# A change to a kernel

A Trainium2 kernel in Tile. Each change is traced through the code before it is run; then its result is given, and at the end why.

## The inputs

From the reference program:

~~~python
D_MODEL = 1024
BATCH = 1
SEQ = 512
DEPTH = 2
HEAD_DIM = 64
GRID_W = 64
Q_BLOCK = 128
EPS = 1e-6
NEG_BIG = -1e30
F_MIN = 1e-6
A_HEADS = 6
A_KV_HEADS = 2
ROPE_THETA = 10000.0
B_HEADS = 4
B_KEY_DIM = 64
B_CHUNK = 64
C_HEADS = 6
C_KV_HEADS = 2
C_BRANCHES = ((128, 1), (512, 4), (2048, 16))
D_FF = 2816
CONV_W = 3
A_W = A_HEADS * HEAD_DIM
B_W = B_HEADS * HEAD_DIM
B_K = B_HEADS * B_KEY_DIM
C_W = C_HEADS * HEAD_DIM
MIX_W = A_W + B_W + C_W
SPLITS = (A_W, A_KV_HEADS * HEAD_DIM, A_KV_HEADS * HEAD_DIM,
          B_K, B_K, B_K, B_W, B_W,
          C_W, C_KV_HEADS * HEAD_DIM, C_KV_HEADS * HEAD_DIM)
IN_W = sum(SPLITS)
kernel_name = "hybrid_parallel_rope_hgrn2_dilated_encoder"
_drawn_inputs = setup_inputs
def setup_inputs(seed: int = 0) -> dict:
    key = jax.random.key(seed)
    ks = jax.random.split(key, 20)
    nrm = lambda k, shape, s: jax.random.normal(k, shape, jnp.float32) * s
    return {
        "x": nrm(ks[0], (BATCH, SEQ, D_MODEL), 1.0),
        "c": nrm(ks[1], (BATCH, D_MODEL), 1.0),
        "w_ada": nrm(ks[2], (DEPTH, D_MODEL, 6 * D_MODEL), D_MODEL ** -0.5),
        "b_ada": nrm(ks[3], (DEPTH, 6 * D_MODEL), 0.01),
        "norm_g": 1.0 + nrm(ks[4], (DEPTH, 2, D_MODEL), 0.01),
        "w_in": nrm(ks[5], (DEPTH, D_MODEL, IN_W), D_MODEL ** -0.5),
        "a_q_norm": 1.0 + nrm(ks[6], (DEPTH, HEAD_DIM), 0.01),
        "a_k_norm": 1.0 + nrm(ks[7], (DEPTH, HEAD_DIM), 0.01),
        "b_lb": nrm(ks[8], (2, DEPTH, B_K), 0.5),
        "b_out_norm": 1.0 + nrm(ks[9], (DEPTH, HEAD_DIM), 0.01),
        "c_q_norm": 1.0 + nrm(ks[10], (DEPTH, HEAD_DIM), 0.01),
        "c_k_norm": 1.0 + nrm(ks[11], (DEPTH, HEAD_DIM), 0.01),
        "w_out": nrm(ks[12], (DEPTH, MIX_W, D_MODEL), MIX_W ** -0.5),
        "w_up": nrm(ks[13], (DEPTH, D_MODEL, 2 * D_FF), D_MODEL ** -0.5),
        "conv_w": nrm(ks[14], (DEPTH, CONV_W, 2 * D_FF), CONV_W ** -0.5),
        "conv_b": nrm(ks[15], (DEPTH, 2 * D_FF), 0.01),
        "w_down": nrm(ks[16], (DEPTH, D_FF, D_MODEL), D_FF ** -0.5),
    }
def setup_inputs(seed=0):
    import zlib
    import numpy as np
    out = dict(_drawn_inputs(seed))
    spreads = {}
    factors = {'norm_g': 4.774,
     'a_q_norm': 8.0,
     'a_k_norm': 8.0,
     'b_out_norm': 8.0,
     'c_q_norm': 8.0,
     'c_k_norm': 8.0,
     'conv_b': 7.222}
    for name, (base, spread) in spreads.items():
        noise = np.random.default_rng([zlib.crc32(name.encode()), seed]).standard_normal(out[name].shape)
        drawn = base * np.exp(spread * noise) if base else spread * noise
        out[name] = __import__('jax').numpy.asarray(drawn.astype(out[name].dtype))
    for name, factor in factors.items():
        out[name] = (out[name] * factor).astype(out[name].dtype)
    return out
~~~

## The kernel

This version passes the check below. Parts that the changes do not touch are left out, as marked.

~~~python
from contextlib import ExitStack
import numpy as np
import concourse.bass as bass
import concourse.tile as tile
from concourse import mybir
from concourse.masks import make_identity
from concourse._compat import with_exitstack
F32 = mybir.dt.float32
F32R = mybir.dt.float32r
BF16 = mybir.dt.bfloat16
U8 = mybir.dt.uint8
AF = mybir.ActivationFunctionType
ALU = mybir.AluOpType
AX = mybir.AxisListType
PSUM = bass.MemoryType.PSUM
P = 128
L = 2
D = 1024
KT = 8
S = 512
TT = 4
HD = 64
EPS = 1e-6
F_MIN = 1e-6
BIG = 1e30
DFF = 2816
NFF = DFF // P
LEVELS = (128, 64, 32, 16)
BASE = 8
def _cols(a):
    a = a.reshape(a.shape[:-1] + (-1, P))
    return np.moveaxis(a, -1, 0)
def _fm(w, cols):
    k = w.shape[0] // P
    out = np.stack([w[:, c] for c in cols])
    return out.reshape(len(cols), k, P, P).transpose(0, 2, 1, 3).reshape(len(cols), P, k * P)
def _tm(w, cols):
    out = np.stack([w[:, c] for c in cols])
    nb = len(cols)
    return out.reshape(nb, 4, 2, P, 512).transpose(0, 1, 3, 2, 4).reshape(nb, 4, P, 1024)
def _consts():
    half = HD // 2
# ... lines 43 to 55 left out
    mult = (d <= 64).astype(np.int64) + ((d <= 256) & (d % 4 == 0)) + ((d <= 1024) & (d % 16 == 0))
# ... lines 57 to 61 left out
    same = s // BASE == tk // BASE
# ... lines 63 to 71 left out
    return dict(rope=rope, alibi=alibi, masks=masks, rst=rst, blk=blk, role=role)
def _arrange(i):
# ... lines 74 to 97 left out
    o["gains"] = np.stack([np.stack([np.concatenate([np.tile(f[a][l], 6), np.tile(f[b][l], 2)])
                                     for a, b in (("a_q_norm", "a_k_norm"), ("c_q_norm", "c_k_norm"))]) for l in range(L)])
    o["lb"] = f["b_lb"].reshape(2, L, 4, 64).transpose(0, 3, 1, 2).reshape(P, L, 4)
    o["gout"] = np.tile(f["b_out_norm"].T, (2, 1))
    o.update(_consts())
    return {k: np.ascontiguousarray(v) for k, v in o.items()}
def interleave(procs, seq=None, log=None):
    live = {n: [0.0, g, sp] for n, (g, sp) in procs.items()}
    seq = iter(seq or "")
    while live:
        want = next(seq, None)
        names = sorted(live, key=lambda n: (n != want, live[n][0]))
        for n in names:
            e = live[n]
            try:
                c = next(e[1])
            except StopIteration:
                del live[n]
                break
            if c is not None:
                if log is not None:
                    log.append(n)
                e[0] += c / e[2]
                break
        else:
            raise RuntimeError("every process waits")
LOG = [[], []]
K = dict(
    speed=[(1.0, 1.0, 1.0, 0.3), (1.0, 1.0, 1.0, 0.3)],
    order=["a v c f0 q0 f1 g0 f2 q1 f3 g1", "a v c f0 q0 f1 g0 f2 q1 f3 g1"],
    seq=[None, None],
    tq0=["mm mm sc sc"] * 2, tv=["hg hg tp tp"] * 2, tq1=["mm mm hg hg"] * 2,
    side0=[1, 1, 1, 1, 1, 1, 1, 1], lside=3,
    wpri=1000, wpri0=1, xq=(), raw=3, ada=2, pb=4, hd=3, he=4, nx=0,
)
@with_exitstack
def trunk(ctx: ExitStack, tc: tile.TileContext, a, out):
    nc = tc.nc
    V, A, G, T = nc.vector, nc.scalar, nc.gpsimd, nc.tensor
    cp = ctx.enter_context(tc.tile_pool(name="cp", bufs=1))
    wp = ctx.enter_context(tc.tile_pool(name="wp", bufs=2))
    hp = ctx.enter_context(tc.tile_pool(name="hp", bufs=1))
    ps = ctx.enter_context(tc.tile_pool(name="ps", bufs=1, space=PSUM))
    def psum(tag):
        return ps.tile([P, 512], F32, tag=tag, bufs=2, name="ps_" + tag)
    def const(name, shape, src, eng=nc.scalar):
        t = cp.tile(shape, F32, name=name)
        eng.dma_start(out=t, in_=src)
        return t
    csb = const("csb", [P, D], a["c"].broadcast_to([P, D]))
    xs = []
    for k in range(KT):
        t = hp.tile([P, S], F32, tag="x", bufs=8, name="x")
        (nc.scalar if k in K["xq"] else nc.sync).dma_start(out=t, in_=a["x"][k])
        xs.append(t)
    b_ada = const("b_ada", [P, L, 48], a["b_ada"], nc.sync)
    norm_g = const("norm_g", [P, L, 2, KT], a["norm_g"], nc.sync)
    last_silu = A.activation(out=csb, in_=csb, func=AF.Silu)
    ones = cp.tile([P, P], F32, name="ones")
    G.memset(ones, 1.0)
    epsc = cp.tile([P, 1], F32, name="epsc")
    G.memset(epsc, EPS)
    wpri = [K["wpri0"]]
    def wload(src, n):
        with tc.high_priority(offset=wpri[0]):
            return wload_(src, n)
    def wload_(src, n):
        raw = wp.tile([P, 1024], F32, tag="raw", bufs=K["raw"], name="raw")
        nc.sync.dma_start(out=raw[:, :n], in_=src)
        hi = wp.tile([P, 1024], F32R, tag="whi", bufs=2, name="whi")
        A.copy(out=hi[:, :n], in_=raw[:, :n])
        lo = wp.tile([P, 1024], F32R, tag="wlo", bufs=2, name="wlo")
        V.tensor_tensor(out=lo[:, :n], in0=raw[:, :n], in1=hi[:, :n].bitcast(F32), op=ALU.subtract)
        return hi, lo
    def dense_fm(acc, src, rhs, k0=0, n=None):
        have = len(rhs)
        n = n or have
        for k0 in range(k0, have, 8):
            nk = min(8, have - k0)
            hi, lo = wload(src[:, k0 * P:(k0 + nk) * P], nk * P)
            for k in range(nk):
                sl = slice(k * P, (k + 1) * P)
                rh, rl = rhs[k0 + k]
                first, last = k0 + k == 0, k0 + k == n - 1
                T.matmul(acc, hi[:, sl], rh, start=first, stop=False)
                T.matmul(acc, hi[:, sl], rl, start=False, stop=False)
                T.matmul(acc, lo[:, sl], rh, start=False, stop=last)
            yield 0.65 * nk
    def dense_tm(accs, src, lhs):
        for c in range(4):
            hi, lo = wload(src[c], 1024)
            for k in range(2):
                kt = 2 * c + k
                lh, ll = lhs[kt]
                wh, wl = hi[:, k * 512:(k + 1) * 512], lo[:, k * 512:(k + 1) * 512]
                for t in range(TT):
                    sl = slice(t * P, (t + 1) * P)
                    T.matmul(accs[t], lh[:, sl], wh, start=kt == 0, stop=False)
                    T.matmul(accs[t], ll[:, sl], wh, start=False, stop=False)
                    T.matmul(accs[t], lh[:, sl], wl, start=False, stop=kt == KT - 1)
            yield 5.2
    def split(x, hi, lo):
        A.copy(out=hi, in_=x)
        V.tensor_tensor(out=lo, in0=x, in1=hi.bitcast(F32), op=ALU.subtract)
    modc = [cp.tile([P, 48], F32, name=f"modc{l}") for l in range(L)]
    def ada(l, j, side=False, w=None, after=None):
        if w is None:
            w = wp.tile([P, D], F32, tag="ada", bufs=K["ada"], name="adaw")
        nc.sync.dma_start(out=w, in_=a["w_ada"][l, j])
        col = modc[l][:, j:j + 1]
        if side:
            G.tensor_tensor(out=w, in0=w, in1=csb, op=ALU.mult)
            with tc.issue_after(after.ins) if after else ExitStack():
                A.activation(out=w, in_=w, func=AF.Copy, accum_out=col)
            G.tensor_tensor(out=col, in0=col, in1=b_ada[:, l, j:j + 1], op=ALU.add)
        else:
            V.tensor_tensor_reduce(out=w, in0=w, in1=csb, scale=1.0, scalar=b_ada[:, l, j:j + 1], op0=ALU.mult, op1=ALU.add,
                                   accum_out=col)
    def hpair():
        hi = hp.tile([P, S], F32R, tag="h", bufs=16, name="h_hi")
        lo = hp.tile([P, S], F32R, tag="h", bufs=16, name="h_lo")
        return hi, lo
    def inv_rms(dst, src, n):
        A.activation(out=dst, in_=src, func=AF.Ln, scale=1.0 / n, bias=epsc[:, 0:1])
        return A.activation(out=dst, in_=dst, func=AF.Exp, scale=-0.5)
    class Norm:
        def __init__(self, new, l, which, both=False):
            self.new, self.l, self.w, self.n, self.both = new, l, which, 0, both
            self.ga = cp.tile([P, KT], F32, tag="ga", name="ga")
            self.acc = None
        def total(self, sq, start, stop):
            if self.acc is None:
                self.acc = psum("tp")
            T.matmul(self.acc, ones, sq, start=start, stop=stop)
        def square(self, x):
            sq = self.new("sq", 3)
            if self.n % 2 and self.both:
                V.tensor_tensor(out=sq, in0=x, in1=x, op=ALU.mult)
            else:
                A.activation(out=sq, in_=x, func=AF.Square)
            if self.n == 0:
                self.ssq = sq
            elif self.n < KT - 1:
                V.tensor_tensor(out=sq, in0=self.ssq, in1=sq, op=ALU.add)
                self.ssq = sq
            else:
                self.total(self.ssq, True, False)
                self.total(sq, False, True)
            self.n += 1
        def rms(self, after=None):
            self.rb = self.new("rb", 1)
            if after is None:
                inv_rms(self.rb, self.acc, D)
                return
            with tc.issue_after(after.ins):
                pre = A.preload_act_table_set("natural_log_exp_and_others")
            with tc.issue_after(pre.ins):
                return inv_rms(self.rb, self.acc, D)
        def gains(self, k0, k1):
            sc = modc[self.l][:, 24 * self.w + 8:24 * self.w + 16]
            V.scalar_tensor_tensor(out=self.ga[:, k0:k1], in0=sc[:, k0:k1], scalar=1.0, in1=norm_g[:, self.l, self.w, k0:k1],
                                   op0=ALU.add, op1=ALU.mult)
        def scaled(self, k, z, x):
            G.tensor_scalar(out=z, in0=x, scalar1=self.ga[:, k:k + 1], scalar2=1.0, op0=ALU.mult, op1=ALU.mult)
        def finish(self, k, z):
            sh = modc[self.l][:, 24 * self.w + k:24 * self.w + k + 1]
            hi, lo = hpair()
            self.last = A.activation(out=hi, in_=z, func=AF.Identity, bias=sh)
            V.scalar_tensor_tensor(out=lo, in0=z, scalar=sh, in1=hi.bitcast(F32), op0=ALU.add, op1=ALU.subtract)
            return hi, lo
    def late(name, shape, dt=F32):
        return cp.tile(shape, dt, name=name)
    conv = late("conv", [P, L, NFF, 2, 4])
    rope = late("rope", [P, 2, TT, HD])
    blk = late("blk", [P, P])
    role = late("role", [P, 2])
# ... lines 274 to 277 left out
    rst = late("rst", [P, S], BF16)
    masks = late("masks", [P, 6, TT, P], U8)
    lbe, lb, lbc, sm = (late(n, [P, L, 4]) for n in ("lbe", "lb", "lbc", "sm"))
    lbm, lbs, cum = (late(n, [P, 4]) for n in ("lbm", "lbs", "cum"))
    def constants(mf, rf, after):
        mf = mf[:, 0:6 * P].rearrange("p (n s) -> p n s", s=P)
        with tc.issue_after(after.ins):
# ... lines 285 to 287 left out
        V.tensor_copy(out=rst, in_=rf)
        V.tensor_copy(out=masks, in_=mf.unsqueeze(2).broadcast_to([P, 6, TT, P]))
        V.tensor_tensor(out=lbm, in0=lbr[:, 0], in1=lbr[:, 1], op=ALU.max)
        for l in range(L):
            V.tensor_tensor(out=lbe[:, l], in0=lbr[:, l], in1=lbm, op=ALU.subtract)
        A.activation(out=lbe, in_=lbe, func=AF.Exp)
        V.tensor_tensor(out=lbs, in0=lbe[:, 0], in1=lbe[:, 1], op=ALU.add)
        V.reciprocal(out=lbs, in_=lbs)
        V.tensor_tensor(out=sm, in0=lbe, in1=lbs.unsqueeze(1).broadcast_to([P, L, 4]), op=ALU.mult)
        V.tensor_copy(out=cum, in_=sm[:, 0])
        V.tensor_tensor(out=lb[:, 0], in0=cum, in1=sm[:, 0], op=ALU.subtract)
# ... lines 299 to 301 left out
        V.tensor_scalar(out=lbc, in0=lb, scalar1=-1.0, scalar2=1.0, op0=ALU.mult, op1=ALU.add)
    hs = []
    for l in range(L):
        xd = a["x"] if l == 0 else xdram
        with tc.tile_pool(name=f"mix{l}", bufs=1) as mp:
            vst = mp.tile([P, TT, 4, 2, HD], F32R, name="vst")
            bi = mp.tile([P, TT, 4, HD], F32, name="bi")
            sgs, fs, qs, done = {}, {}, {}, set()
            os_ = []
            def w(tag, bufs=1, dt=F32, n=512):
                return mp.tile([P, n], dt, tag=tag, bufs=bufs, name=tag)
            def need(*keys):
                while not all(k in done for k in keys):
                    yield None
            def sigmoid(dst, src):
                A.activation(out=dst, in_=src, func=AF.Exp, scale=-1.0)
                A.activation(out=dst, in_=dst, func=AF.Ln, bias=1.0)
                A.activation(out=dst, in_=dst, func=AF.Exp, scale=-1.0)
            tags = dict(sq=("p", K["pb"]), rb=("hqq", 1))
            nm_ = Norm(lambda tag, bufs: w(*tags[tag]), 0, 0, both=True) if l == 0 else None
            def first():
                nm = nm_
                for k in range(KT):
                    nm.square(xs[k])
                rms = nm.rms(last_silu)
                os_.extend(hp.tile([P, S], F32, tag="x", bufs=8, name="o") for _ in range(KT))
                room = []
                for k in range(2 * KT):
                    r = k % 6
                    room.append(None if r < 2 else mp.tile([P, D], F32, tag=("pth", "ptl")[r % 2], bufs=2, name="adaw"))
                for k in range(KT):
                    ada(0, 8 + k, w=room[2 * k])
                    ada(0, k, side=K["side0"][k], w=room[2 * k + 1], after=rms)
                    nm.gains(k, k + 1)
                    z = w("hE", K["he"])
                    V.scalar_tensor_tensor(out=z, in0=xs[k], scalar=nm.ga[:, k:k + 1], in1=nm.rb, op0=ALU.mult, op1=ALU.mult)
                    hs.append(nm.finish(k, z))
                    yield
            def proj_f(h):
                acc = psum("mm")
                yield from dense_fm(acc, a["w_inf"][l, h], hs)
                f = w("hf", 2)
                sigmoid(f, acc)
                V.tensor_scalar(out=f, in0=f, scalar1=lbc[:, l, h:h + 1], scalar2=lb[:, l, h:h + 1], op0=ALU.mult, op1=ALU.add)
                V.tensor_scalar(out=f, in0=f, scalar1=F_MIN, scalar2=None, op0=ALU.max)
                fs[h] = f
                done.add(f"f{h}")
            def proj_q(i):
                acc = psum("mm")
                yield from dense_fm(acc, a["w_inf"][l, 4 + i], hs)
                for j in range(2):
                    q = w("hq", 2)
                    A.copy(out=q[0:64], in_=acc[64 * j:64 * j + 64])
                    A.copy(out=q[64:128], in_=acc[64 * j:64 * j + 64])
                    qs[2 * i + j] = q
                done.add(f"q{i}")
            def proj_g(i):
                acc = psum("mm")
                yield from dense_fm(acc, a["w_inf"][l, 6 + i], hs)
                sg = w("sg", 2)
                sigmoid(sg, acc)
                V.scalar_tensor_tensor(out=sg, in0=sg, scalar=gout[:, l:l + 1], in1=acc, op0=ALU.mult, op1=ALU.mult)
                sgs[i] = sg
                done.add(f"g{i}")
            def proj_v():
                accs = [psum(g) for g in K['tv'][l].split()]
                yield from dense_tm(accs, a["w_int"][l, 0], hs)
                for t in range(TT):
                    src = accs[t][:, 0:256].rearrange("p (h d) -> p h d", d=HD)
                    A.copy(out=vst[:, t, :, 0, :], in_=src)
                    V.tensor_tensor(out=vst[:, t, :, 1, :], in0=src, in1=vst[:, t, :, 0, :].bitcast(F32), op=ALU.subtract)
                    A.copy(out=bi[:, t], in_=accs[t][:, 256:512].rearrange("p (h d) -> p h d", d=HD))
                done.add("v")
            def proj_qk(m, xgs):
                accs = [psum(g) for g in (K['tq0'], K['tq1'])[m][l].split()]
                yield from dense_tm(accs, a["w_int"][l, 1 + m], hs)
                gq = w("gq")
                nc.scalar.dma_start(out=gq, in_=a["gains"][l, m:m + 1, :].broadcast_to([P, 512]))
                G.tensor_scalar(out=gq[:, 0:384], in0=gq[:, 0:384], scalar1=(0.125, -0.125)[m], scalar2=1.0,
                                op0=ALU.mult, op1=ALU.mult)
                v3 = lambda z: z.rearrange("p (h d) -> p h d", d=HD)
                v5 = lambda z: z.rearrange("p (h g s d) -> p h g s d", g=2, s=2, d=16)
                sss, mine = [], []
                for t in range(TT):
                    acc = accs[t]
                    xg = os_[5 * m + t] if t < 3 else w("qxg")
                    V.tensor_tensor(out=xg, in0=acc, in1=gq, op=ALU.mult)
                    sq = w("p", K['pb'])
                    A.activation(out=sq, in_=acc, func=AF.Square)
                    ss = mp.tile([P, 8], F32, tag="qss", bufs=4, name="qss")
                    V.tensor_reduce(out=ss, in_=v3(sq), axis=AX.X, op=ALU.add)
                    sss.append(ss)
                    mine.append(xg)
                    yield 0.5
                for t in range(TT):
                    ss, xg = sss[t], mine[t]
                    rs = mp.tile([P, 3, 8], F32, tag="qrs", bufs=2, name="qrs")
                    r_, v_, u_ = rs[:, 0], rs[:, 1], rs[:, 2]
                    inv_rms(r_, ss, HD)
                    V.tensor_scalar(out=v_, in0=ss, scalar1=1.0 / HD, scalar2=EPS, op0=ALU.mult, op1=ALU.add)
                    V.tensor_tensor(out=u_, in0=r_, in1=r_, op=ALU.mult)
                    V.tensor_tensor(out=u_, in0=u_, in1=v_, op=ALU.mult)
                    V.tensor_scalar(out=u_, in0=u_, scalar1=-0.5, scalar2=1.5, op0=ALU.mult, op1=ALU.add)
                    V.tensor_tensor(out=r_, in0=r_, in1=u_, op=ALU.mult)
                    if m == 0:
                        t1 = w("p", K['pb'])
                        t2 = w("p", K['pb'])
                        G.tensor_tensor(out=v3(t1), in0=v3(xg), in1=rope[:, 0, t].unsqueeze(1).broadcast_to([P, 8, HD]), op=ALU.mult)
                        sn = rope[:, 1, t].rearrange("p (g s d) -> p g s d", s=2, d=16)
                        for g in range(2):
                            G.tensor_tensor(out=v5(t2)[:, :, g], in0=v5(xg)[:, :, g, ::-1, :],
                                            in1=sn[:, g].unsqueeze(1).broadcast_to([P, 8, 2, 16]), op=ALU.mult)
                        V.tensor_tensor(out=xg, in0=t1, in1=t2, op=ALU.add)
                    V.tensor_tensor(out=v3(xg), in0=v3(xg), in1=r_.unsqueeze(2).broadcast_to([P, 8, HD]), op=ALU.mult)
                    xgs.append(xg)
                    yield 0.5
                done.add(f"qk{m}")
            def stack(g, xgs, stacks):
                grp = mp.tile([P, 5, S], F32R, tag="qkT", bufs=2, name="qkT")
                stacks[g] = grp
                for t in range(TT):
                    xg = xgs[t]
                    qv = xg[:, 192 * g:192 * g + 192].rearrange("p (h d) -> p h d", d=HD)
                    kv = xg[:, 384 + 64 * g:448 + 64 * g]
                    kb = kv.unsqueeze(1).broadcast_to([P, 2, HD])
                    st = mp.tile([P, 5, 2, HD], F32R, tag="qkst", bufs=2, name="qkst")
                    A.copy(out=st[:, 0:3, 0], in_=qv)
                    V.tensor_tensor(out=st[:, 0:3, 1], in0=qv, in1=st[:, 0:3, 0].bitcast(F32), op=ALU.subtract)
                    A.copy(out=st[:, 3], in_=kb)
                    V.tensor_tensor(out=st[:, 4], in0=kb, in1=st[:, 3].bitcast(F32), op=ALU.subtract)
                    sl = slice(t * P, (t + 1) * P)
                    fl = lambda n: st[:, n].rearrange("p c d -> p (c d)").bitcast(F32)
                    tp = psum("tp")
                    for n in range(4):
                        T.transpose(tp[:, n * P:(n + 1) * P], fl(n), ident)
                    A.copy(out=grp[:, 0:4, sl], in_=tp.rearrange("p (n q) -> p n q", q=P))
                    tp = psum("tp")
                    T.transpose(tp[:, 0:P], fl(4), ident)
                    A.copy(out=grp[:, 4, sl], in_=tp[:, 0:P])
                    yield 1.5
            def attend(m, h, stacks):
# ... lines 443 to 448 left out
                for t in range(TT):
                    sl = slice(t * P, (t + 1) * P)
                    if t % 2 == 0:
                        pth = mp.tile([P, TT, 2 * P], F32R, tag="pth", bufs=2, name="pth")
                        ptl = mp.tile([P, TT, 2 * P], F32R, tag="ptl", bufs=2, name="ptl")
# ... lines 454 to 456 left out
                    mx = mp.tile([P, 4], F32, tag="mx", bufs=4, name="mx")
# ... lines 458 to 483 left out
                tmp = mp.tile([64, S], F32, tag="p", bufs=K['pb'], name="avt")
# ... lines 485 to 488 left out
            def hgrn(h):
# ... lines 490 to 550 left out
                dc = mp.tile([P, 4], F32, tag="hdc", bufs=1, name="hdc")
# ... lines 552 to 568 left out
                st = mp.tile([P, TT, HD], F32, tag="hst", bufs=1, name="hst")
# ... lines 570 to 589 left out
            def hgrn_out(i):
                o = os_[3 + i]
                sq = w("hE", K['he'])
                A.activation(out=sq, in_=o, func=AF.Square)
                acc = psum("hg")
                T.matmul(acc, blk, sq, start=True, stop=True)
                inv_rms(sq, acc, HD)
                V.tensor_tensor(out=sq, in0=sq, in1=sgs[i], op=ALU.mult)
                V.tensor_tensor(out=o, in0=o, in1=sq, op=ALU.mult)
                yield 3.0
            def b_side():
                for i in range(2):
                    yield from need(f"q{i}")
                    for j in range(2):
                        yield from need(f"f{2 * i + j}")
                        yield from hgrn(2 * i + j)
                    yield from need(f"g{i}")
                    yield from hgrn_out(i)
                done.add("b")
            xgA, xgC, stA, stC = [], [], {}, {}
            def a_side():
                yield from need("qk0")
                yield from stack(0, xgA, stA)
                yield from stack(1, xgA, stA)
                yield from need("v")
                for h in range(3):
                    yield from attend(0, h, stA)
                yield from need("qk1")
                yield from stack(0, xgC, stC)
                for h in range(3, 6):
                    yield from attend(0, h, stA)
                done.add("a")
                yield from stack(1, xgC, stC)
                for h in range(6):
                    yield from attend(1, h, stC)
            ms, waccs = [], []
            def dense():
                jobs = dict(f0=proj_f(0), f1=proj_f(1), f2=proj_f(2), f3=proj_f(3), q0=proj_q(0), q1=proj_q(1), g0=proj_g(0),
                            g1=proj_g(1), v=proj_v(), a=proj_qk(0, xgA), c=proj_qk(1, xgC))
                order = K['order'][l].split()
                if l == 0:
                    nf = first()
                    head = [jobs[n] for n in order[:2]]
                    for c in range(4):
                        next(nf)
                        next(nf)
                        if c == 1:
                            constants(w("tab", 2, n=896), w("hkT"), nm_.last)
                        for g in head:
                            yield next(g)
                    wpri[0] = K["wpri"]
                for n in order:
                    g = jobs[n]
                    yield from g
                yield from need("a", "b")
                for k in range(5):
                    ms.append(hpair())
                    split(os_[k], *ms[k])
                for f in range(4):
                    acc = psum(("mm", "hg")[f // 2])
                    waccs.append(acc)
                    yield from dense_fm(acc, a["w_out"][l, f], ms, n=8)
            def late_ada():
                if l == 0:
                    yield from need("v")
                    for n, j in enumerate(list(range(16, 24)) + list(range(32, 40)) + list(range(24, 32))):
                        ada(0, j, side=K["lside"] and n % K["lside"] == 1)
                        yield 1.2
            if l > 0:
                os_.extend(hp.tile([P, S], F32, tag="x", bufs=8, name="o") for _ in range(KT))
            sp = K["speed"][l]
            interleave(dict(d=(dense(), sp[0]), b=(b_side(), sp[1]), a=(a_side(), sp[2]), m=(late_ada(), sp[3])), K["seq"][l], LOG[l])
            for k in range(5, KT):
                ms.append(hpair())
                split(os_[k], *ms[k])
        with tc.tile_pool(name=f"nrmb{l}", bufs=1) as np_:
            new = lambda tag, bufs: np_.tile([P, S], F32, tag=tag, bufs=bufs, name=tag)
            nm = Norm(new, l, 1)
            nm.gains(0, KT)
            xs, zs = [], []
            for k in range(KT):
                t = hp.tile([P, S], F32, tag="x", bufs=8, name="x")
                nc.scalar.dma_start(out=t, in_=xd[k])
                if k < 4:
                    acc = waccs[k]
                    for _ in dense_fm(acc, a["w_out"][l, k], ms, k0=5, n=8):
                        pass
                else:
                    acc = psum(("mm", "sc")[k // 2 % 2])
                    for _ in dense_fm(acc, a["w_out"][l, k], ms):
                        pass
                V.scalar_tensor_tensor(out=t, in0=acc, scalar=modc[l][:, 16 + k:17 + k], in1=t, op0=ALU.mult, op1=ALU.add)
                xs.append(t)
                nm.square(t)
                zs.append(new("xg", KT))
                nm.scaled(k, zs[k], t)
            nm.rms()
            hs = []
            for k in range(KT):
                V.tensor_tensor(out=zs[k], in0=zs[k], in1=nm.rb, op=ALU.mult)
                hs.append(nm.finish(k, zs[k]))
        adas = []
        if l == 0:
            adas += [(0, j) for j in range(40, 48)]
        if l + 1 < L:
            adas += [(l + 1, j) for j in list(range(8, 16)) + list(range(8)) + list(range(16, 48))]
        total, traced = len(adas), 0
        with tc.tile_pool(name=f"ffn{l}", bufs=1) as fp:
            acts = []
            def conv_u(acc, i, j):
                wv = lambda n: conv[:, l, i, j, n:n + 1]
                u = fp.tile([P, S], F32, tag=f"u{j}", bufs=2, name="u")
                A.activation(out=u, in_=acc, func=AF.Identity, scale=wv(1), bias=wv(3))
                V.scalar_tensor_tensor(out=u[:, 1:S], in0=acc[:, 0:S - 1], scalar=wv(0), in1=u[:, 1:S], op0=ALU.mult, op1=ALU.add)
                V.scalar_tensor_tensor(out=u[:, 0:S - 1], in0=acc[:, 1:S], scalar=wv(2), in1=u[:, 0:S - 1], op0=ALU.mult, op1=ALU.add)
                return u
            for i in range(NFF):
                us = []
                for j in range(2):
                    acc = psum(("mm", "sc")[i % 2])
                    for _ in dense_fm(acc, a["w_up"][l, 2 * i + j], hs):
                        pass
                    us.append(conv_u(acc, i, j))
                last_silu = A.activation(out=us[0], in_=us[0], func=AF.Silu)
                G.tensor_tensor(out=us[0], in0=us[0], in1=us[1], op=ALU.mult)
                hi = fp.tile([P, S], F32R, tag="ahi", bufs=NFF, name="ahi")
                lo = fp.tile([P, S], F32R, tag="alo", bufs=NFF, name="alo")
                split(us[0], hi, lo)
                acts.append((hi, lo))
                while adas and total - len(adas) < total * (i + 1) * 2 / (3 * NFF):
                    ada(*adas.pop(0))
            with tc.tile_pool(name=f"nrma{l}", bufs=1) as np_:
                if l + 1 < L:
                    xdram = nc.dram_tensor(f"xd{l}", (KT, P, S), F32, kind="Internal").ap()
                    new = lambda tag, bufs: np_.tile([P, S], F32, tag=tag, bufs=bufs, name=tag)
                    nm = Norm(new, l + 1, 0)
                    hs, zs = [], []
                for k in range(KT):
                    acc = psum("mm")
                    for _ in dense_fm(acc, a["w_down"][l, k], acts):
                        if adas:
                            ada(*adas.pop(0))
                    V.scalar_tensor_tensor(out=xs[k], in0=acc, scalar=modc[l][:, 40 + k:41 + k], in1=xs[k], op0=ALU.mult, op1=ALU.add)
                    if l == L - 1:
                        nc.scalar.dma_start(out=out[k], in_=xs[k])
                    else:
                        nc.scalar.dma_start(out=xdram[k], in_=xs[k])
                        nm.square(xs[k])
                        if not k:
                            nm.gains(0, KT)
                        zs.append(hp.tile([P, S], F32, tag="h", bufs=16, name="xg"))
                        nm.scaled(k, zs[k], xs[k])
                while adas:
                    ada(*adas.pop(0))
                if l + 1 < L:
                    nm.rms(last_silu)
                    for k in range(KT):
                        z = new("z", 2)
                        V.tensor_tensor(out=z, in0=zs[k], in1=nm.rb, op=ALU.mult)
                        hs.append(nm.finish(k, z))
def build(nc, arrays):
    args = {}
    for name, v in arrays.items():
        args[name] = nc.dram_tensor(f"in_{name}", v.shape, mybir.dt.from_np(v.dtype), kind="ExternalInput").ap()
    out = nc.dram_tensor("out_0", (KT, P, S), F32, kind="ExternalOutput").ap()
    with tile.TileContext(nc) as tc:
        trunk(tc, args, out)
def kernel(**inputs):
    import concourse.bacc as bacc
    from concourse.bass_utils import run_bass_kernel_spmd as run
    nc = bacc.Bacc("TRN2", target_bir_lowering=False, num_devices=1)
    arrays = _arrange(inputs)
    build(nc, arrays)
    r = run(nc, [{f"in_{k}": v for k, v in arrays.items()}], core_ids=[0])
    y = np.asarray(r.results[0]["out_0"])
    return np.ascontiguousarray(y.transpose(2, 0, 1).reshape(1, S, D))
~~~

## The check

Each version is built for the chip and then run in the instruction-level simulator with its race detector on. The run must end, and the outputs must be finite and agree with the reference within bounds. A version can fail by a data race, a semaphore race, a deadlock, NaN or inf, wrong values, a read of memory that it has not written, or a refusal by the build. The simulator fills memory that was never written with NaN and refuses most reads of bytes that still belong to an earlier tile. Tile gives a tile its slot at its first write; tiles of one tag take their slots in the order in which the code first writes them, while other ready work may be reordered; a deadlock over slots is found when the kernel is built.

## Change 1, to the kernel above

~~~diff
--- before.py
+++ after.py
@@ -27,6 +27,7 @@
 NFF = DFF // P
 LEVELS = (128, 64, 32, 16)
 BASE = 8
+ALL, HALVES = slice(0, S), (slice(0, S // 2), slice(S // 2, S))
 def _cols(a):
     a = a.reshape(a.shape[:-1] + (-1, P))
     return np.moveaxis(a, -1, 0)
@@ -128,7 +129,7 @@
     seq=[None, None],
     tq0=["mm mm sc sc"] * 2, tv=["hg hg tp tp"] * 2, tq1=["mm mm hg hg"] * 2,
     side0=[1, 1, 1, 1, 1, 1, 1, 1], lside=3,
-    wpri=1000, wpri0=1, xq=(), raw=3, ada=2, pb=4, hd=3, he=4, nx=0,
+    wpri=1000, wpri0=1, xq=(), raw=3, ada=2, pb=4, hd=3, he=4, wo=["05 15 25 35"] * 2, wob="mm mm hg hg mm mm sc sc".split(),
 )
 @with_exitstack
 def trunk(ctx: ExitStack, tc: tile.TileContext, a, out):
@@ -158,12 +159,15 @@
     epsc = cp.tile([P, 1], F32, name="epsc")
     G.memset(epsc, EPS)
     wpri = [K["wpri0"]]
+    def wraw(src, n):
+        raw = wp.tile([P, 1024], F32, tag="raw", bufs=K["raw"], name="raw")
+        nc.sync.dma_start(out=raw[:, :n], in_=src)
+        return raw
     def wload(src, n):
         with tc.high_priority(offset=wpri[0]):
             return wload_(src, n)
     def wload_(src, n):
-        raw = wp.tile([P, 1024], F32, tag="raw", bufs=K["raw"], name="raw")
-        nc.sync.dma_start(out=raw[:, :n], in_=src)
+        raw = wraw(src, n)
         hi = wp.tile([P, 1024], F32R, tag="whi", bufs=2, name="whi")
         A.copy(out=hi[:, :n], in_=raw[:, :n])
         lo = wp.tile([P, 1024], F32R, tag="wlo", bufs=2, name="wlo")
@@ -183,18 +187,35 @@
                 T.matmul(acc, hi[:, sl], rl, start=False, stop=False)
                 T.matmul(acc, lo[:, sl], rh, start=False, stop=last)
             yield 0.65 * nk
-    def dense_tm(accs, src, lhs):
-        for c in range(4):
-            hi, lo = wload(src[c], 1024)
+    def dense_half(acc, hi, lo, rhs, k0, n, sl):
+        for k in range(hi.shape[-1] // P):
+            rh, rl = (t[:, sl] for t in rhs[k0 + k])
+            wsl = slice(k * P, (k + 1) * P)
+            T.matmul(acc[:, sl], hi[:, wsl], rh, start=k0 + k == 0, stop=False)
+            T.matmul(acc[:, sl], hi[:, wsl], rl, start=False, stop=False)
+            T.matmul(acc[:, sl], lo[:, wsl], rh, start=False, stop=k0 + k == n - 1)
+    def dense_tm(accs, src, lhs, halves=False):
+        def go(c, hi, lo, ts):
             for k in range(2):
                 kt = 2 * c + k
                 lh, ll = lhs[kt]
                 wh, wl = hi[:, k * 512:(k + 1) * 512], lo[:, k * 512:(k + 1) * 512]
-                for t in range(TT):
+                for t in ts:
                     sl = slice(t * P, (t + 1) * P)
                     T.matmul(accs[t], lh[:, sl], wh, start=kt == 0, stop=False)
                     T.matmul(accs[t], ll[:, sl], wh, start=False, stop=False)
                     T.matmul(accs[t], lh[:, sl], wl, start=False, stop=kt == KT - 1)
+        c0 = 0
+        if halves:
+            ws = [wload(src[c], 1024) for c in range(2)]
+            for ts in ((0, 1), (2, 3)):
+                for c in range(2):
+                    go(c, *ws[c], ts)
+                    yield 2.6
+            c0 = 2
+        for c in range(c0, 4):
+            hi, lo = wload(src[c], 1024)
+            go(c, hi, lo, range(TT))
             yield 5.2
     def split(x, hi, lo):
         A.copy(out=hi, in_=x)
@@ -222,49 +243,47 @@
         return A.activation(out=dst, in_=dst, func=AF.Exp, scale=-0.5)
     class Norm:
         def __init__(self, new, l, which, both=False):
-            self.new, self.l, self.w, self.n, self.both = new, l, which, 0, both
+            self.new, self.l, self.w, self.both = new, l, which, both
             self.ga = cp.tile([P, KT], F32, tag="ga", name="ga")
-            self.acc = None
-        def total(self, sq, start, stop):
+            self.acc, self.rb, self.sq = None, None, []
+        def total(self, sq, sl, start, stop):
             if self.acc is None:
                 self.acc = psum("tp")
-            T.matmul(self.acc, ones, sq, start=start, stop=stop)
-        def square(self, x):
-            sq = self.new("sq", 3)
-            if self.n % 2 and self.both:
-                V.tensor_tensor(out=sq, in0=x, in1=x, op=ALU.mult)
+            T.matmul(self.acc[:, sl], ones, sq[:, sl], start=start, stop=stop)
+        def square(self, k, x, sl=ALL):
+            if len(self.sq) == k:
+                self.sq.append(self.new("sq", 3))
+            sq = self.sq[k]
+            if k % 2 and self.both:
+                V.tensor_tensor(out=sq[:, sl], in0=x[:, sl], in1=x[:, sl], op=ALU.mult)
             else:
-                A.activation(out=sq, in_=x, func=AF.Square)
-            if self.n == 0:
-                self.ssq = sq
-            elif self.n < KT - 1:
-                V.tensor_tensor(out=sq, in0=self.ssq, in1=sq, op=ALU.add)
-                self.ssq = sq
-            else:
-                self.total(self.ssq, True, False)
-                self.total(sq, False, True)
-            self.n += 1
-        def rms(self, after=None):
-            self.rb = self.new("rb", 1)
-            if after is None:
-                inv_rms(self.rb, self.acc, D)
-                return
-            with tc.issue_after(after.ins):
-                pre = A.preload_act_table_set("natural_log_exp_and_others")
-            with tc.issue_after(pre.ins):
-                return inv_rms(self.rb, self.acc, D)
+                A.activation(out=sq[:, sl], in_=x[:, sl], func=AF.Square)
+            if 0 < k < KT - 1:
+                V.tensor_tensor(out=sq[:, sl], in0=self.sq[k - 1][:, sl], in1=sq[:, sl], op=ALU.add)
+            elif k == KT - 1:
+                self.total(self.sq[k - 1], sl, True, False)
+                self.total(sq, sl, False, True)
+        def rms(self, after=None, sl=ALL):
+            if self.rb is None:
+                self.rb = self.new("rb", 1)
+            with ExitStack() as es:
+                if after is not None:
+                    with tc.issue_after(after.ins):
+                        pre = A.preload_act_table_set("natural_log_exp_and_others")
+                    es.enter_context(tc.issue_after(pre.ins))
+                return inv_rms(self.rb[:, sl], self.acc[:, sl], D)
         def gains(self, k0, k1):
             sc = modc[self.l][:, 24 * self.w + 8:24 * self.w + 16]
             V.scalar_tensor_tensor(out=self.ga[:, k0:k1], in0=sc[:, k0:k1], scalar=1.0, in1=norm_g[:, self.l, self.w, k0:k1],
                                    op0=ALU.add, op1=ALU.mult)
         def scaled(self, k, z, x):
             G.tensor_scalar(out=z, in0=x, scalar1=self.ga[:, k:k + 1], scalar2=1.0, op0=ALU.mult, op1=ALU.mult)
-        def finish(self, k, z):
+        def finish(self, k, z, pair, sl=ALL):
             sh = modc[self.l][:, 24 * self.w + k:24 * self.w + k + 1]
-            hi, lo = hpair()
+            hi, lo = (t[:, sl] for t in pair)
+            z = z[:, sl]
             self.last = A.activation(out=hi, in_=z, func=AF.Identity, bias=sh)
             V.scalar_tensor_tensor(out=lo, in0=z, scalar=sh, in1=hi.bitcast(F32), op0=ALU.add, op1=ALU.subtract)
-            return hi, lo
     def late(name, shape, dt=F32):
         return cp.tile(shape, dt, name=name)
     conv = late("conv", [P, L, NFF, 2, 4])
@@ -322,7 +341,7 @@
             def first():
                 nm = nm_
                 for k in range(KT):
-                    nm.square(xs[k])
+                    nm.square(k, xs[k])
                 rms = nm.rms(last_silu)
                 os_.extend(hp.tile([P, S], F32, tag="x", bufs=8, name="o") for _ in range(KT))
                 room = []
@@ -335,7 +354,8 @@
                     nm.gains(k, k + 1)
                     z = w("hE", K["he"])
                     V.scalar_tensor_tensor(out=z, in0=xs[k], scalar=nm.ga[:, k:k + 1], in1=nm.rb, op0=ALU.mult, op1=ALU.mult)
-                    hs.append(nm.finish(k, z))
+                    hs.append(hpair())
+                    nm.finish(k, z, hs[k])
                     yield
             def proj_f(h):
                 acc = psum("mm")
@@ -374,7 +394,7 @@
                 done.add("v")
             def proj_qk(m, xgs):
                 accs = [psum(g) for g in (K['tq0'], K['tq1'])[m][l].split()]
-                yield from dense_tm(accs, a["w_int"][l, 1 + m], hs)
+                yield from dense_tm(accs, a["w_int"][l, 1 + m], hs, l > 0 and m == 0)
                 gq = w("gq")
                 nc.scalar.dma_start(out=gq, in_=a["gains"][l, m:m + 1, :].broadcast_to([P, 512]))
                 G.tensor_scalar(out=gq[:, 0:384], in0=gq[:, 0:384], scalar1=(0.125, -0.125)[m], scalar2=1.0,
@@ -622,7 +642,13 @@
                 yield from stack(1, xgC, stC)
                 for h in range(6):
                     yield from attend(1, h, stC)
-            ms, waccs = [], []
+                    if h % 2:
+                        done.add(f"o{5 + h // 2}")
+            ms, waccs = [], {}
+            def mixed(n):
+                while len(ms) < n:
+                    ms.append(hpair())
+                    split(os_[len(ms) - 1], *ms[-1])
             def dense():
                 jobs = dict(f0=proj_f(0), f1=proj_f(1), f2=proj_f(2), f3=proj_f(3), q0=proj_q(0), q1=proj_q(1), g0=proj_g(0),
                             g1=proj_g(1), v=proj_v(), a=proj_qk(0, xgA), c=proj_qk(1, xgC))
@@ -642,13 +668,16 @@
                     g = jobs[n]
                     yield from g
                 yield from need("a", "b")
-                for k in range(5):
-                    ms.append(hpair())
-                    split(os_[k], *ms[k])
-                for f in range(4):
-                    acc = psum(("mm", "hg")[f // 2])
-                    waccs.append(acc)
-                    yield from dense_fm(acc, a["w_out"][l, f], ms, n=8)
+                for e in K["wo"][l].split():
+                    f, n = int(e[0]), int(e[1])
+                    if n > 5:
+                        yield from need(f"o{n - 1}")
+                    mixed(n)
+                    acc, k0 = waccs.get(f, (None, 0))
+                    if acc is None:
+                        acc = psum(K["wob"][f])
+                    yield from dense_fm(acc, a["w_out"][l, f], ms[:n], k0=k0, n=KT)
+                    waccs[f] = acc, n
             def late_ada():
                 if l == 0:
                     yield from need("v")
@@ -659,35 +688,43 @@
                 os_.extend(hp.tile([P, S], F32, tag="x", bufs=8, name="o") for _ in range(KT))
             sp = K["speed"][l]
             interleave(dict(d=(dense(), sp[0]), b=(b_side(), sp[1]), a=(a_side(), sp[2]), m=(late_ada(), sp[3])), K["seq"][l], LOG[l])
-            for k in range(5, KT):
-                ms.append(hpair())
-                split(os_[k], *ms[k])
-        with tc.tile_pool(name=f"nrmb{l}", bufs=1) as np_:
-            new = lambda tag, bufs: np_.tile([P, S], F32, tag=tag, bufs=bufs, name=tag)
+            mixed(KT)
+            tags = dict(xg=["hE"] * K["he"] + ["hd"] * (KT - K["he"]), sq=["hat", "hkT", "hqq"] * 3, rb=["hf"])
+            bufs = dict(hE=K["he"], hd=K["hd"], hf=2)
+            def new(tag, _):
+                t = tags[tag].pop(0)
+                return w(t, bufs.get(t, 1))
             nm = Norm(new, l, 1)
             nm.gains(0, KT)
-            xs, zs = [], []
+            xs, zs, halves = [], [], []
             for k in range(KT):
                 t = hp.tile([P, S], F32, tag="x", bufs=8, name="x")
                 nc.scalar.dma_start(out=t, in_=xd[k])
-                if k < 4:
-                    acc = waccs[k]
-                    for _ in dense_fm(acc, a["w_out"][l, k], ms, k0=5, n=8):
-                        pass
-                else:
-                    acc = psum(("mm", "sc")[k // 2 % 2])
-                    for _ in dense_fm(acc, a["w_out"][l, k], ms):
-                        pass
-                V.scalar_tensor_tensor(out=t, in0=acc, scalar=modc[l][:, 16 + k:17 + k], in1=t, op0=ALU.mult, op1=ALU.add)
                 xs.append(t)
-                nm.square(t)
-                zs.append(new("xg", KT))
-                nm.scaled(k, zs[k], t)
-            nm.rms()
-            hs = []
-            for k in range(KT):
-                V.tensor_tensor(out=zs[k], in0=zs[k], in1=nm.rb, op=ALU.mult)
-                hs.append(nm.finish(k, zs[k]))
+            def residual(k, acc, sl=ALL):
+                t = xs[k]
+                V.scalar_tensor_tensor(out=t[:, sl], in0=acc[:, sl], scalar=modc[l][:, 16 + k:17 + k], in1=t[:, sl], op0=ALU.mult, op1=ALU.add)
+                nm.square(k, t, sl)
+                if len(zs) == k:
+                    zs.append(new("xg", KT))
+                nm.scaled(k, zs[k][:, sl], t[:, sl])
+            for k in range(KT - 2):
+                acc, k0 = waccs.get(k, (None, 0))
+                if acc is None:
+                    acc = psum(K["wob"][k])
+                for _ in dense_fm(acc, a["w_out"][l, k], ms, k0=k0, n=KT):
+                    pass
+                residual(k, acc)
+            last = [(k, psum(K["wob"][k]), *wload(a["w_out"][l, k], D)) for k in range(KT - 2, KT)]
+            hs = [hpair() for _ in range(KT)]
+            for sl in HALVES:
+                for k, acc, hi, lo in last:
+                    dense_half(acc, hi, lo, ms, 0, KT, sl)
+                    residual(k, acc, sl)
+                nm.rms(None, sl)
+                for k in range(KT):
+                    V.tensor_tensor(out=zs[k][:, sl], in0=zs[k][:, sl], in1=nm.rb[:, sl], op=ALU.mult)
+                    nm.finish(k, zs[k], hs[k], sl)
         adas = []
         if l == 0:
             adas += [(0, j) for j in range(40, 48)]
@@ -704,12 +741,18 @@
                 V.scalar_tensor_tensor(out=u[:, 0:S - 1], in0=acc[:, 1:S], scalar=wv(2), in1=u[:, 0:S - 1], op0=ALU.mult, op1=ALU.add)
                 return u
             for i in range(NFF):
+                accs = [psum(("mm", "sc")[i % 2]) for _ in range(2)]
+                if i == 0:
+                    ws = [wload(a["w_up"][l, j], D) for j in range(2)]
+                    for sl in HALVES:
+                        for j in range(2):
+                            dense_half(accs[j], *ws[j], hs, 0, KT, sl)
                 us = []
                 for j in range(2):
-                    acc = psum(("mm", "sc")[i % 2])
-                    for _ in dense_fm(acc, a["w_up"][l, 2 * i + j], hs):
-                        pass
-                    us.append(conv_u(acc, i, j))
+                    if i:
+                        for _ in dense_fm(accs[j], a["w_up"][l, 2 * i + j], hs):
+                            pass
+                    us.append(conv_u(accs[j], i, j))
                 last_silu = A.activation(out=us[0], in_=us[0], func=AF.Silu)
                 G.tensor_tensor(out=us[0], in0=us[0], in1=us[1], op=ALU.mult)
                 hi = fp.tile([P, S], F32R, tag="ahi", bufs=NFF, name="ahi")
@@ -724,29 +767,47 @@
                     new = lambda tag, bufs: np_.tile([P, S], F32, tag=tag, bufs=bufs, name=tag)
                     nm = Norm(new, l + 1, 0)
                     hs, zs = [], []
-                for k in range(KT):
+                def residual(k, acc, sl=ALL):
+                    V.scalar_tensor_tensor(out=xs[k][:, sl], in0=acc[:, sl], scalar=modc[l][:, 40 + k:41 + k], in1=xs[k][:, sl],
+                                           op0=ALU.mult, op1=ALU.add)
+                    if l + 1 < L:
+                        nm.square(k, xs[k], sl)
+                        if len(zs) == k:
+                            zs.append(hp.tile([P, S], F32, tag="h", bufs=16, name="xg"))
+                        nm.scaled(k, zs[k][:, sl], xs[k][:, sl])
+                for k in range(KT if l == L - 1 else KT - 1):
                     acc = psum("mm")
                     for _ in dense_fm(acc, a["w_down"][l, k], acts):
                         if adas:
                             ada(*adas.pop(0))
-                    V.scalar_tensor_tensor(out=xs[k], in0=acc, scalar=modc[l][:, 40 + k:41 + k], in1=xs[k], op0=ALU.mult, op1=ALU.add)
-                    if l == L - 1:
-                        nc.scalar.dma_start(out=out[k], in_=xs[k])
-                    else:
-                        nc.scalar.dma_start(out=xdram[k], in_=xs[k])
-                        nm.square(xs[k])
-                        if not k:
-                            nm.gains(0, KT)
-                        zs.append(hp.tile([P, S], F32, tag="h", bufs=16, name="xg"))
-                        nm.scaled(k, zs[k], xs[k])
+                    if k == 0 and l + 1 < L:
+                        nm.gains(0, KT)
+                    residual(k, acc)
+                    nc.scalar.dma_start(out=(out if l == L - 1 else xdram)[k], in_=xs[k])
                 while adas:
                     ada(*adas.pop(0))
                 if l + 1 < L:
-                    nm.rms(last_silu)
-                    for k in range(KT):
-                        z = new("z", 2)
-                        V.tensor_tensor(out=z, in0=zs[k], in1=nm.rb, op=ALU.mult)
-                        hs.append(nm.finish(k, z))
+                    k = KT - 1
+                    src = a["w_down"][l, k]
+                    ws = [(8 * c, *wload(src[:, c * D:(c + 1) * D], D)) for c in range(2)]
+                    with tc.high_priority(offset=wpri[0]):
+                        raw = wraw(src[:, 2 * D:DFF], DFF - 2 * D)
+                        for c, n in ((16, 4), (20, 2)):
+                            hi, lo = (fp.tile([P, S], F32R, tag=f"u{j}", bufs=2, name="wu")[:, 0:n * P] for j in range(2))
+                            split(raw[:, (c - 16) * P:(c - 16 + n) * P], hi, lo)
+                            ws.append((c, hi, lo))
+                    acc = psum("mm")
+                    hs = [hpair() for _ in range(KT)]
+                    for n, sl in enumerate(HALVES):
+                        for c, hi, lo in ws:
+                            dense_half(acc, hi, lo, acts, c, NFF, sl)
+                        residual(k, acc, sl)
+                        nm.rms(None if n else last_silu, sl)
+                        for i in range(KT):
+                            z = new("z", 2)
+                            V.tensor_tensor(out=z[:, sl], in0=zs[i][:, sl], in1=nm.rb[:, sl], op=ALU.mult)
+                            nm.finish(i, z, hs[i], sl)
+                    nc.scalar.dma_start(out=xdram[k], in_=xs[k])
 def build(nc, arrays):
     args = {}
     for name, v in arrays.items():
~~~

### Trace

1. Hunks in order.
 - `ALL`, `HALVES`: slices 0:512, 0:256, 256:512. `K`: `nx` dropped; `wo`, `wob` added.
 - `wraw` split out of `wload_`: tag `raw`, 3 slots.
 - `dense_half`: matmuls into one column half of a PSUM tile. `dense_tm(halves)`: two `wload` pairs held over two passes of token tiles.
 - `Norm`: list `sq`, slices, one `rb`; `finish` takes the pair from outside.
 - `first`: makes the pair itself. `proj_qk`: halves for `l > 0 and m == 0`.
 - `mixed`, `wo` loop: `ms` and `waccs` (now a dict).
 - The `nrmb` pool goes; its tiles now use `mp` tags `hE`, `hd`, `hat`, `hkT`, `hqq`, `hf`. The last two `w_out` blocks run by halves.
 - FFN: block `i == 0` by halves. `w_down` k = 7 by halves at layer 0, with weights in `raw`, `whi`, `wlo`, `u0`, `u1`; `hs` in tag `h` (16), `z` in tag `z` (2).

2. `dense_half` and the written-bits. `start=k0 + k == 0` fires once per half. Does the second half's `start` damage the first? The Trainium skill's PSUM page says that a first matmul clears bits, not data, over the whole bank. In the `w_out` block k = 6, the half 0:256 runs all 8 k tiles before 256:512 starts, so no group is open when the bits are cleared, and the finished sums stay. In `w_down`, `ws` covers k0 = 0 (8 tiles), 8 (8), 16 (4), 20 (2), total 22 = `NFF`; `stop` falls at 21. The norm total closes its two matmuls per half as well. No partial sum is lost.

3. Weight slices for the tail. `raw` holds columns 2048:2816, n = 768. c = 16 takes 0:512 and c = 20 takes 512:768; `hi.shape[-1] // P` gives 4 and 2. Tags `u0` and `u1` have 2 slots each and two tiles each here, waiting only for the last `conv_u` users. `whi` and `wlo` have 2 slots for the two `wload` pairs. Every byte read by a matmul is written by `split` or `wload_`; the slots fit.

4. `dense_tm` with halves. `ws` holds both `whi` slots; c = 2 needs slot 0, released after `go(0, ..., (2, 3))`, which depends only on `hs`. The four `accs` are separate tiles, each started at kt = 0, and the order kt = 0, 1, then 2 to 7 holds for each. This closes on the loop `for ts in ((0, 1), (2, 3))`.

5. `wo`: entries "05 15 25 35" give f = 0..3, n = 5, `dense_fm` with k0 = 0, 5 tiles; later k0 = 5, n = 8, nk = 3, `last` at 7. `wob` gives mm, mm, hg, hg, mm, mm, sc, sc. Indices agree. `done.add(f"o{...}")` is not awaited at n = 5.

6. The `w_out` norm tiles. `sq` goes hat, hkT, hqq, hat, ...; `sq[6]` needs `sq[3]` free, whose last reader is the add for k = 4. Fine. `xg` gives hE four times and hd four times, but `hd=3`. So `zs[7]` waits for `zs[4]`, whose last access is `finish(4, ..., second half)`. Is that a cycle? That access needs `rb[:, 256:512]`, hence `nm.square(7, ...)` of the second half, which reads `xs[7]`, not `zs[7]`. Half-one work for tile 4 can be issued while `scaled(7)` waits, since other ready work may be reordered. The printed dependencies do not close a loop here; it is a stall and a possible risk. How hgrn declares `hat` and `hd` lies in left-out lines.

7. `h` slots in that same place. `hs` needs `ms` released: the last `ms` reader is `dense_half` for k = 7, second half, which does not wait for `hs`. It closes on `dense_half(acc, hi, lo, ms, 0, KT, sl)` being independent of `finish`.

8. Layer 0's `nrma` block, tag `h` with 16 slots. FFN inputs `hs` free their slots after the last `w_up` matmuls. Then `zs.append(hp.tile([P, S], F32, tag="h", bufs=16, name="xg"))` takes 8 slots: `zs[0..6]` in the loop to `KT - 1`, `zs[7]` in `residual(7, acc, first half)`. Eight slots remain. `hs = [hpair() for _ in range(KT)]` wants 16, two per pair, taken at the first write in `finish(i, z, hs[i], sl)`.

9. First half, by hand. i = 0..3: `z` written, `finish` writes hi and lo; 2 slots each, so the 8 free slots are gone. i = 4: `hs[4]` hi has no slot; it needs the release of a `zs` tile. The earlier form read each `zs[k]` once, so `zs[0]` was free after k = 0. Now `zs[0]` is read again: `V.tensor_tensor(out=z[:, sl], in0=zs[i][:, sl], ...)` in the second half. Its release therefore waits for the second-half read at i = 0.

10. Can the second half run ahead, as in step 6? The residual and `rb` of the second half can: the `w_down` matmuls read `acts`, and `rb` needs only `sq` and `acc`. The read of `zs[0][:, 256:512]` writes a fresh `z = new("z", 2)`. That tile is the ninth of tag `z`; first writes of one tag follow code order, so the tiles for i = 4, 5, 6, 7 of the first half come first. The two slots go to z for i = 4 and i = 5, once i = 2 and 3 are done. Each is released only after its `finish`, and `finish(4)` writes `hs[4]`, which has no slot.

11. The cycle: `hs[4]` waits for a `zs` tile; every `zs` tile waits for its second-half read; those reads write z tiles number 9 and up; z number 7 (i = 6, first half) waits for z of i = 4; z of i = 4 waits for the write of `hs[4]`. No edge depends on timing. Even with all `zs` tiles considered, each `zs[i]` has a second-half read, so no other release breaks it.

12. Remaining places. FFN `i == 0`: `accs` of two mm tiles, two `wload` pairs, halves complete per bank; `dense_fm` is skipped by `if i`. `xdram[7]` is stored after both residual halves. `gains` now precedes `residual(0)`. `rms` keeps `issue_after` chained through `pre`. Operands are as before, only with 256 columns, and the engines are unchanged. Nothing there fails earlier in the build.

13. Weighing. The slot cycle in layer 0's final norm holds on every schedule and is met when the kernel is built. The `hd` shortage of step 6 is a second, less certain candidate of the same kind. The forecast is that the build stops on a deadlock over slots of tags `h` and `z`.

Verdict before the run: it deadlocks (chance of passing: 4 in 100).

### Result

The version deadlocked.

~~~text
DeadlockException: Deadlock detected!
Tile whi_6498 (needed by I-6499, InstTensorCopy from kernel.py::172) is waiting for a slot of tag 'whi' (without tag= or offset=, a tile's tag is its name) of pool 'wp' (bufs=2); all of that tag's slots are held by whi_6438, whi_6444.
Tile h_hi_6193 (needed by I-6297, InstActivation from kernel.py::285) is waiting for a slot of tag 'h' of pool 'hp' (bufs=16); all of that tag's slots are held by h_hi_6185, h_hi_6187, h_hi_6189, h_hi_6191, h_lo_6186, h_lo_6188, h_lo_6190, h_lo_6192, xg_5562, xg_5663, xg_5764, xg_5865, xg_5966, xg_6067, xg_6159, xg_6273.
Tile z_6303 (needed by I-6304, InstTensorTensor from kernel.py::808) is waiting for a slot of tag 'z' (without tag= or offset=, a tile's tag is its name) of pool 'nrma0' (bufs=2); all of that tag's slots are held by z_6295, z_6299.
Tile raw_6788 (needed by I-6789, InstDMACopy from kernel.py::164) is waiting for a slot of tag 'raw' (without tag= or offset=, a tile's tag is its name) of pool 'wp' (bufs=3); all of that tag's slots are held by raw_6496, raw_6526, raw_6644.
If the tiles on a line above must be live at the same time, raise bufs= for their tag or give some of them another tag.
  line 823, in kernel: build(nc, arrays)
  line 816, in build: with tile.TileContext(nc) as tc:
~~~

## Trying a fix

Steps 8 to 11 found it. h_hi_6193 is `hs[4]`, needed by I-6297; the holders are four pairs and eight `xg`, ending in xg_6273. z_6303 is held off by z_6295 and z_6299. Waits on whi_6498 and raw_6788 likely follow. Scaling in place inside `xs` removes the eight `h` tiles.

~~~diff
--- before.py
+++ after.py
@@ -773,7 +773,6 @@
                     if l + 1 < L:
                         nm.square(k, xs[k], sl)
-                        if len(zs) == k:
-                            zs.append(hp.tile([P, S], F32, tag="h", bufs=16, name="xg"))
-                        nm.scaled(k, zs[k][:, sl], xs[k][:, sl])
+                        nc.scalar.dma_start(out=xdram[k][:, sl], in_=xs[k][:, sl])
+                        nm.scaled(k, xs[k][:, sl], xs[k][:, sl])
                 for k in range(KT if l == L - 1 else KT - 1):
                     acc = psum("mm")
@@ -784,5 +783,6 @@
                         nm.gains(0, KT)
                     residual(k, acc)
-                    nc.scalar.dma_start(out=(out if l == L - 1 else xdram)[k], in_=xs[k])
+                    if l == L - 1:
+                        nc.scalar.dma_start(out=out[k], in_=xs[k])
                 while adas:
                     ada(*adas.pop(0))
@@ -806,7 +806,6 @@
                         for i in range(KT):
                             z = new("z", 2)
-                            V.tensor_tensor(out=z[:, sl], in0=zs[i][:, sl], in1=nm.rb[:, sl], op=ALU.mult)
+                            V.tensor_tensor(out=z[:, sl], in0=xs[i][:, sl], in1=nm.rb[:, sl], op=ALU.mult)
                             nm.finish(i, z, hs[i], sl)
-                    nc.scalar.dma_start(out=xdram[k], in_=xs[k])
 def build(nc, arrays):
     args = {}
~~~

The 16 `h` slots now serve only the 16 `hs` tiles, so `finish(4)` can write and the two `z` slots turn over. Each slice is stored to `xdram` before it is scaled in place, so layer 1 reads the unscaled residual. No tile is added. Layer 1's `os_` tiles wait for the second-half reads of `xs`, which need none of them. A second fault in layer 1, hidden until now, is the main risk. Chance of passing: 85 in 100.

The patched version passed the check.

The pass confirms that step 6's four `xg` tiles on three `hd` slots do not deadlock in either layer, and that no second fault which the check can find was hidden. The patch cures the fault and keeps both halves. It gives up an overlap: each in-place `scaled` waits for the `xdram` store to read its slice. No run tested the three hunks separately, and the patched version was not run on a chip.

## Why change 1 failed

A slot comes back only after the tile's last access, and first writes of one tag follow code order. A second pass that rereads `zs` must therefore not sit behind first-pass outputs that need the slots of `zs`.

Before the change each `zs[k]` had one read there, so slots came back as pairs needed them: the sixteenth `hs` tile was written when the last `zs` tile had been read.

On a chip. The build stops while the instructions are being ordered, so no program exists and nothing reaches a chip.

The trace in hindsight. The forecast was right. Steps 8 to 11 decided it, and they hold. Step 6 left a doubt, resting partly on left-out `hgrn` lines: four `xg` tiles on the three slots of `hd`. The message names no wait on `hd`, and the patched version keeps those tiles and passes in both layers. Step 13's "second, less certain candidate" is thus not borne out: the place is at most a stall. The values argued in steps 2 to 5 and 12 could not be tested in the version that did not build; the patched version keeps those lines, apart from the `xdram[7]` store, now made by halves, and its outputs agree with the reference within bounds.

To carry over. When a loop is split into two passes that reread tiles, check whether tiles now live until the second pass share a tag with outputs of the first. Count the slots, then follow the first-write order of every small tag the second pass needs to release them.
